# A change to a kernel

A Trainium2 kernel in raw Bass. Each change is traced through the code before it is run; then its result is given, and at the end why.

## The inputs

From the reference program:

~~~python
D_MODEL = 1024
BATCH = 1
SEQ = 256
DEPTH = 2
GRID_W = 64
CTX_LEN = 256
HEAD_DIM = 64
ROPE_THETA = 10000.0
NORM_EPS = 1e-6
NEG_INF = -1e30
A_HEADS = 8
A_KV_HEADS = 2
A_WINDOW = 128
A_BLOCK = 128
B_HEADS = 8
NA_ROWS = 8
NA_COLS = 16
NA_COL_BLOCK = 16
NA_BAND = 32
C_HEADS = 4
C_VDIM = 2 * HEAD_DIM
C_BLOCK = 128
PEER_HEADS = 8
PEER_KEYS = 128
PEER_TOPK = 16
PEER_QDIM = 256
N_EXPERTS = PEER_KEYS * PEER_KEYS
PEER_CHUNK = 128
A_Q_W = A_HEADS * HEAD_DIM
A_KV_W = A_KV_HEADS * HEAD_DIM
B_W = B_HEADS * HEAD_DIM
C_QK_W = C_HEADS * 2 * HEAD_DIM
C_V_W = C_HEADS * C_VDIM
IN_SPLITS = (A_Q_W, A_KV_W, A_KV_W, B_W, B_W, B_W, C_QK_W, C_QK_W, C_V_W, D_MODEL, D_MODEL, D_MODEL)
IN_W = 6912
kernel_name = "hybrid_dit_gqa_natten_diffattn_peer"
_drawn_inputs = setup_inputs
def setup_inputs(seed: int = 0) -> dict:
    key = jax.random.key(seed)
    ks = jax.random.split(key, 24)
    D = D_MODEL
    def nrm(k, shape, s):
        return jax.random.normal(k, shape, jnp.float32) * s
    return {
        "x": nrm(ks[0], (BATCH, SEQ, D), 1.0),
        "c": nrm(ks[1], (BATCH, D), 1.0),
        "ctx": nrm(ks[2], (BATCH, CTX_LEN, D), 1.0),
        "c_ctx": nrm(ks[3], (D,), 1.0),
        "w_mod": nrm(ks[4], (DEPTH, D, 6 * D), 0.5 * D ** -0.5),
        "b_mod": nrm(ks[5], (DEPTH, 6 * D), 0.01),
        "g_norm1": 1.0 + nrm(ks[6], (DEPTH, D), 0.05),
        "g_norm2": 1.0 + nrm(ks[7], (DEPTH, D), 0.05),
        "w_in": nrm(ks[8], (DEPTH, D, IN_W), D ** -0.5),
        "a_sink": nrm(ks[9], (DEPTH, A_HEADS), 0.5),
        "b_rpb": nrm(ks[10], (DEPTH, B_HEADS, 2 * NA_ROWS - 1, 2 * NA_COLS - 1), 0.1),
        "c_lambda": nrm(ks[11], (DEPTH, 4, HEAD_DIM), 0.1),
        "c_subln": 1.0 + nrm(ks[12], (DEPTH, C_V_W), 0.05),
        "w_branch_a": nrm(ks[13], (DEPTH, A_Q_W, D), A_Q_W ** -0.5),
        "w_branch_b": nrm(ks[14], (DEPTH, B_W, D), B_W ** -0.5),
        "w_branch_c": nrm(ks[15], (DEPTH, C_V_W, D), C_V_W ** -0.5),
        "w_out": nrm(ks[16], (DEPTH, D, D), D ** -0.5),
        "peer_wq": nrm(ks[17], (DEPTH, D, PEER_HEADS * PEER_QDIM), D ** -0.5),
        "peer_keys": nrm(ks[18], (DEPTH, PEER_HEADS, 2, PEER_KEYS, PEER_QDIM // 2), (PEER_QDIM // 2) ** -0.5),
        "peer_u": nrm(ks[19], (DEPTH, N_EXPERTS, D), D ** -0.5),
        "peer_v": nrm(ks[20], (DEPTH, N_EXPERTS, D), PEER_HEADS ** -0.5),
        "g_final": 1.0 + nrm(ks[21], (D,), 0.05),
    }
def setup_inputs(seed=0):
    import zlib
    import numpy as np
    out = dict(_drawn_inputs(seed))
    spreads = {}
    factors = {'b_mod': 3.599,
     'g_norm1': 3.926,
     'g_norm2': 2.738,
     'a_sink': 8.0,
     'b_rpb': 8.0,
     'c_lambda': 3.005,
     'c_subln': 4.996}
    for name, (base, spread) in spreads.items():
        noise = np.random.default_rng([zlib.crc32(name.encode()), seed]).standard_normal(out[name].shape)
        drawn = base * np.exp(spread * noise) if base else spread * noise
        out[name] = __import__('jax').numpy.asarray(drawn.astype(out[name].dtype))
    for name, factor in factors.items():
        out[name] = (out[name] * factor).astype(out[name].dtype)
    return out
~~~

## The kernel

This version passes the check below. Parts that the changes do not touch are left out, as marked.

~~~python
import math
from contextlib import ExitStack
import numpy as np
import concourse.bass as bass
from concourse import mybir
P = 128
D = 1024
DC = D // P
N_LAT = 256
N_CTX = 256
T = N_LAT + N_CTX
TT = T // P
DEPTH = 2
# ... lines 14 to 22 left out
LAM_INIT = [0.8 - 0.6 * math.exp(-0.3 * l) for l in range(DEPTH)]
# ... lines 24 to 26 left out
MOD_UNITS = 6 * DC
MOD_PAIRS = MOD_UNITS // 2
# ... lines 29 to 38 left out
MOD_PARTS = [(0, 0, MOD_FIRST), (0, MOD_FIRST, MOD_GROUPS), (1, 0, MOD_GROUPS // 2), (1, MOD_GROUPS // 2, MOD_GROUPS)]
# ... lines 40 to 47 left out
STREAMS = [[0], [0]]
PASSES = [(0, 0), (0, 1), (1, 0)]
RUN_UNIT = [0, 0, 0, FIRST_KEY]
# ... lines 51 to 53 left out
FRONT, CTX_Q, LAT_1, CTX_1 = range(4)
PROJ0, V0, V_HALF0 = [0], [0], [0]
for _e in range(4):
# ... lines 57 to 63 stand in the diff
BIASED = {}
for _l in range(DEPTH):
    for _n, (_, _s, _u, _q) in enumerate(STEPS[_l]):
        if _s == 0 and 4 <= _u < 8:
            BIASED[STEP0[_l] + _n] = len(BIASED)
# ... lines 69 to 91 left out
def spread(first, *runs):
    at = []
    for ticks, slots in runs:
        at += [first + k * slots // ticks for k in range(ticks)]
        first += slots
# ... lines 97 to 114 left out
RUNS, QKV_AT, MERGE_AT, WOUT_AT, WQ_AT = [], [], [], [], []
def _number():
    at, dram = 0, 0
# ... lines 118 to 124 left out
    first = MOD_PAIRS
# ... lines 126 to 147 left out
    first = dram
# ... lines 149 to 166 left out
C_G1, C_G2, C_BMOD, C_SUBLN = 0, DC, 2 * DC, 2 * DC + MOD_UNITS
C_LAYER = C_SUBLN + 4
# ... lines 169 to 171 left out
C_ALL = C_SINK + DEPTH * 8
K_IDENT, K_ONES, K_IOTA, K_ROT, K_SEL, K_FOLD, K_MASK, K_ALL = 0, 128, 256, 384, 512, 576, 640, 1152
def build(nc, x_in, small_in, lambda_in, const_in_dram, rope_in, bias_in, stream_in, experts_in, out):
# ... lines 175 to 181 left out
    with ctx:
# ... lines 183 to 187 left out
        small = sb("small", [P, C_ALL])
        const = sb("const", [P, K_ALL])
        cond = sb("cond", [P, DC, 32])
        modcs = [sb(f"modc{l}", [P, MOD_UNITS, 2]) for l in range(DEPTH)]
        gains = [[sb(f"a{l}{k}", [P, DC, 2]) for k in range(2)] for l in range(DEPTH)]
        stat = sb("stat", [P, 2, 12])
        lam = sb("lam", [P, 12])
        ps = ctx.enter_context(nc.psum_tensor("ps", [P, 8, 512], fp32))
        ident = const[:, K_IDENT:K_IDENT + P]
        ones = const[:, K_ONES:K_ONES + P]
# ... lines 198 to 211 left out
        def rounded_at(at, name, chunks, width, count=1):
            with ExitStack() as spot:
                if at:
                    spot.enter_context(nc.sbuf_tensor(name + "_before", [P, at], fp32))
                return [spot.enter_context(nc.sbuf_tensor(f"{name}{i}", [P, chunks, width], fp32r)) for i in range(count)]
        def split_at(at, name, chunks, width):
            return rounded_at(at, name, chunks, width, 2)
        DUP, ACCS, DOTS, ACTS, DIAG, INDEX, GATES, FREE = 16384, 20480, 21504, 21760, 22016, 22528, 23040, 23552
        F_BEST, F_PICK, F_WORK, F_NORM = FREE, FREE + 1024, FREE + 1808, FREE + 9856
        C_V, C_K, C_QY = FREE + 2320, FREE + 4624, FREE + 6928
# ... lines 222 to 232 stand in the diff
        def units(at, count):
            return words(at, count * N_LAT).rearrange("p (u t) -> p u t", u=count)
        def kept(at, chunks):
            return spare[:, at:at + chunks * N_LAT].rearrange("p (c t) -> p c t", c=chunks)
        h1_plain = units(L_H1, DC)
        h1c_plain, h2_plain = kept(0, DC), kept(0, DC)
        feat_lat_l = units(8192, NU), units(L_FEAT, NU)
        feat_ctx_l = units(C_K, NU - FIRST_KEY), units(4096, NU - FIRST_KEY)
        query_c, yt_c, m_c = units(C_QY, FIRST_KEY), units(C_QY, 12), units(C_K, DC)
        lambdas_sb = words(0, DEPTH * 4 * HD).rearrange("p (l d) -> p l d", l=DEPTH)
        def values_at(at, tiles):
            return (words(at, tiles * 128).rearrange("p (t c) -> p t c", t=tiles),
                    words(at + tiles * 128, tiles * 512).rearrange("p (t c) -> p t c", t=tiles),
                    words(at + tiles * 640, tiles * 512).rearrange("p (t c) -> p t c", t=tiles))
# ... lines 247 to 251 left out
        def squarely(at):
            return words(at, 2048).rearrange("p (b m k) -> p b m k", b=2, m=2)
        prob_l = squarely(15872), squarely(8704)
# ... lines 255 to 263 stand in the diff
                   spare[:, PAIR + 512:PAIR + 1024].rearrange("p (b t) -> p b t", b=2))
        prob_c, probt_c, prob_odd = [part.rearrange("p (m q k) -> p m q k", m=2, q=2) for part in (
            spare[:, PAIR:PAIR + 1024], spare[:, PAIR + 1024:PAIR + 2048], words(C_ODD, 1024))]
        probs_c = (prob_c, prob_odd)
        stat_c = words(C_RSTD + 8, 24).rearrange("p (w m q) -> p w m q", w=6, m=2)
        head_sq_c, sig_c = kept(PAIR + 1024, 4), kept(PAIR + 1024, 4)
        head_diag_c = spare[:, PAIR:PAIR + 1024].rearrange("p (h t k) -> p h t k", h=4, t=2)
        head_rstd_c = words(C_RSTD, 8).rearrange("p (h t) -> p h t", h=4)
        def norm_views(n):
            if n == 0:
                return (words(18944, T), words(19456, 2 * T).rearrange("p (b t) -> p b t", b=2),
                        words(20480, 2 * T).rearrange("p (b t) -> p b t", b=2))
# ... lines 276 to 281 left out
        dots, acts = words(DOTS, PICKS), words(ACTS, PICKS)
        diag = words(DIAG, DIAGS * HALF).rearrange("p (b k) -> p b k", b=DIAGS)
        index = words(INDEX, 512).bitcast(u32).rearrange("p (r n) -> p r n", r=2)
# ... lines 285 to 318 left out
        root_ready = sem("root_ready")
# ... lines 320 to 335 left out
        y_done = sem("y_done")
        y_copied = sem("y_copied")
        cn_sq = sem("cn_sq")
        cn_sum = sem("cn_sum")
        head_diag_ready = sem("head_diag_ready")
        head_spread = sem("head_spread")
        cn_ready = sem("cn_ready")
# ... lines 343 to 362 left out
        y_hi_ready = sem("y_hi_ready")
        y_lo_ready = sem("y_lo_ready")
# ... lines 365 to 384 left out
        def root_at(n=None, i=None):
            return (0, 2, 3, 5, 6, 7, 9, 10)[n] if n is not None else (1, 4, 8)[i]
# ... lines 387 to 434 left out
        def tile_of(t):
            return slice(t * P, (t + 1) * P)
# ... lines 437 to 446 left out
        def _(sp):
            sp.dma_start(small[:, :], small_in).then_inc(small_in_sem, 16)
# ... lines 449 to 471 left out
        def _(pe):
            mm = nc.tensor.matmul
# ... lines 474 to 486 left out
            def mod_columns(part, bank):
                l, first, end = MOD_PARTS[part]
# ... lines 489 to 494 left out
            def mod(part, banks):
                l, first, end = MOD_PARTS[part]
# ... lines 497 to 507 left out
            def sums(n):
# ... lines 509 to 647 left out
            def proj(e):
                p0, first = QKV_AT[e], RUN_UNIT[e]
# ... lines 650 to 702 left out
            def attention(l):
                steps = STEPS[l]
                def scores(n):
                    _, s, u, qt = steps[n]
                    a = STEP0[l] + n
# ... lines 708 to 711 left out
                    for m in range(2):
                        rows64 = slice(64 * m, 64 * m + 64)
                        query = feature(l, s, q)[rows64, qt * P:(qt + 1) * P]
                        for at, ks in enumerate([0, 1] if s == 0 else [1]):
                            last = mm(ps[:, 2 * (a % 2) + m, at * N_LAT:(at + 1) * N_LAT], query,
                                      feature(l, ks, k)[rows64, :], start=True, stop=True)
                    last.then_inc(scores_done, 1)
                def transposes(n):
                    _, s, u, qt = steps[n]
                    a = STEP0[l] + n
# ... lines 722 to 724 left out
                    for m in range(2 if u < 8 else 1):
                        for t in range(TT if s == 0 else 2):
                            last = nc.tensor.transpose(ps[:, 4 + m, t * P:(t + 1) * P],
                                                       prob_l[l][:, a % 2, m, t * P:(t + 1) * P], ident)
                    last.then_inc(probt_done, 1)
                def values(n):
                    _, s, u, qt = steps[n]
                    a = STEP0[l] + n
                    nt = TT if s == 0 else 2
                    pe.wait_ge(probt_copied, a + 1)
                    if a >= 2:
                        pe.wait_ge(y_copied, a - 1)
                    y = ps[:, 6 + a % 2, 0:P]
                    for m in range(2 if u < 8 else 1):
                        for t in range(nt):
                            tile = TT - nt + t
                            if u < 4:
                                v, at = value_tile(l, 0, tile)[:, 64 * m:64 * m + 64], slice(64 * m, 64 * m + 64)
# ... lines 743 to 747 left out
                            last = mm(y[at, :], v, probt_l[l][:, a % 2, m, t * P:(t + 1) * P],
                                      start=(t == 0), stop=(t == nt - 1))
                    last.then_inc(y_done, 1)
# ... lines 751 to 756 stand in the diff
                    if n + 2 < len(steps):
                        scores(n + 2)
# ... lines 759 to 775 stand in the diff
                for c in range(count):
                    b = MERGE_BLOCK[item] + c
                    if b % BLOCKS == 0:
                        wait_dense(p0 + b // BLOCKS)
# ... lines 780 to 801 stand in the diff
                pe.wait_ge(m_ready, DC * (l + 1))
                for j in range(DC):
                    if j % 2 == 0:
                        wait_dense(p0 + j // 2)
                    for c in range(DC):
                        last = mm3(ps[:, j, 0:n], dense_slot(p0, j * DC + c), [half[:, c, :] for half in m_out[l]],
                                   c == 0, c == DC - 1)
                    last.then_inc(wout_done, 1)
            def key_tile(r, tt, g):
# ... lines 811 to 820 left out
                for u in range(4 * g, 4 * g + 4):
                    last = mm(ps[:, key_bank(r, tt, g), (u % 4) * P:(u % 4 + 1) * P], pq[:, u, tt * P:(tt + 1) * P],
                              keys_r[r][:, u * P:(u + 1) * P], start=True, stop=True)
                last.then_inc(keys_done, 1)
            def context_query():
                p0 = QKV_AT[CTX_Q]
                for u in range(FIRST_KEY):
# ... lines 828 to 831 left out
                    for c in range(DC):
                        if u == 0:
                            pe.wait_ge(h_ready, 2 * DC + c + 1)
                        last = mm(ps[:, 2 + u % 2, 0:N_LAT], raw_slot(p0, u * DC + c), h1c_plain[:, c, :],
# ... lines 836 to 839 left out
            def context_attention():
# ... lines 841 to 863 left out
                def values(u):
                    a = CTX0 + u
                    pe.wait_ge(probt_copied, a + 1)
                    if u >= 1:
                        pe.wait_ge(y_copied, a)
# ... lines 869 to 880 left out
                    last.then_inc(y_done, 1)
# ... lines 882 to 893 left out
            def context_head_norm():
                yield
                for h in range(4):
                    pe.wait_ge(cn_sq, 4 + h + 1)
# ... lines 898 to 900 left out
                last.then_inc(cn_sum, 1)
                yield
                yield
                for h in range(4):
                    pe.wait_ge(head_diag_ready, 4 + h + 1)
                    mm(ps[:, 4 + h, 0:N_CTX], ones, head_diag_c[:, h, :, :].rearrange("p t k -> p (t k)"),
                       start=True, stop=True).then_inc(head_spread, 1)
# ... lines 908 to 910 left out
            def context_merge():
                p0 = MERGE_AT[1]
                for item in range(6 * DC):
                    branch = item % 6 // 2
                    if item == 0:
                        pe.wait_ge(cn_ready, 8)
# ... lines 917 to 919 left out
                    for c in range(count):
# ... lines 921 to 923 left out
                        src = h1c_plain[:, c, :] if item % 2 == 0 else yt_c[:, 4 * branch + c, :]
# ... lines 925 to 943 left out
            def spread_tokens(r, part, sources):
                tt, half = part // 2, part % 2
# ... lines 946 to 1055 left out
            def behind_lat():
                yield from wq_rest(0)
                pe.wait_ge(sides_found, 4)
                yield from sums(2)
# ... lines 1060 to 1065 left out
                yield from sums(3)
# ... lines 1067 to 1072 left out
            def behind_ctx():
# ... lines 1074 to 1078 left out
                yield from sums(4)
# ... lines 1080 to 1084 left out
                    pass
            pe.wait_ge(cond_ready, 1)
            at_once(sums(0))
# ... lines 1088 to 1095 stand in the diff
            wq(0)
            gather(0, idle(REST_TICKS), behind_lat())
            gather(1, picks_of_context(), behind_ctx())
            at_once(update(1, 1))
# ... lines 1100 to 1107 stand in the diff
            wq(2)
            gather(2, idle(REST_TICKS), behind_last())
            at_once(update(2, 1))
            at_once(sums(7))
        @block.scalar
        def _(act):
            act.dma_start(const[:, :], const_in_dram).then_inc(inputs_in, 16)
            act.dma_start(x[:, :, :], x_in).then_inc(inputs_in, 16)
            def root(at, of):
                act.wait_ge(inverse_ready, at + 1)
                nc.scalar.activation(of, of, ACT.Sqrt).then_inc(root_ready, 1)
            def split(d):
# ... lines 1120 to 1122 left out
                nc.scalar.activation(wt_hi[:, d % 2, :], ring[:, DENSE[d] % RING, :], ACT.Copy)\
                    .then_inc(dense_hi_ready, 1)
            def squares(n):
                need, c0, c1 = norm_x(n)
                sq = norm_views(n)[2]
                for c in range(DC):
# ... lines 1129 to 1139 left out
                    nc.scalar.activation(sq[:, c % 2, 0:c1 - c0], x[:, c, c0:c1], ACT.Square).then_inc(sq_ready, 1)
                    if c % 2 == 1:
                        yield
            def copy_row(part, g, bank):
                l, first, _ = MOD_PARTS[part]
# ... lines 1145 to 1148 left out
                nc.scalar.activation(mod_rows_l[l][:, at:at + 512], ps[:, bank, :], ACT.Copy).then_inc(mod_row_copied, 1)
            def copy_columns(part, bank):
                l, first, end = MOD_PARTS[part]
# ... lines 1152 to 1154 left out
                nc.scalar.activation(mod_raw[:, 4 * first:4 * end, :],
                                     ps[:, bank, 0:8 * (end - first)].rearrange("p (u s) -> p u s", s=2),
                                     ACT.Copy).then_inc(mod_cols_copied, 1)
            def mod(part, banks):
                l, first, end = MOD_PARTS[part]
# ... lines 1160 to 1202 left out
            def proj_both():
                row = MOD_FIRST
                mods = 2 * MOD_FIRST
                for k, (name, u) in enumerate(UNITS):
# ... lines 1207 to 1210 left out
                    else:
                        nc.scalar.activation(feature(0, 0, k), ps[:, k % 4, 0:N_LAT], ACT.Copy)
                        nc.scalar.activation(feature(0, 1, k), ps[:, k % 4, N_LAT:T], ACT.Copy).then_inc(proj_copied, 1)
# ... lines 1214 to 1252 left out
            def lat_high():
                act.wait_ge(dot_done, 2 * PICKS)
                nc.scalar.activation(h1_lat[0][:, :, :], h1_plain, ACT.Copy).then_inc(lat_hi_ready, 1)
            def attention(l):
                steps = STEPS[l]
                prob, probt = prob_l[l], probt_l[l]
                def exps(i):
                    _, s, u, qt = steps[i]
                    a = STEP0[l] + i
                    nk = T if s == 0 else N_CTX
# ... lines 1263 to 1272 left out
                def copy_probt(i):
                    _, s, u, qt = steps[i]
                    a = STEP0[l] + i
                    nk = T if s == 0 else N_CTX
                    m = 2 if u < 8 else 1
                    act.wait_ge(probt_done, a + 1)
                    if a >= 2:
# ... lines 1280 to 1299 stand in the diff
                    act.wait_ge(added, 2 * (DC * l + j + 1))
                    if j == 0:
                        act.wait_ge(y_lo_ready, 12 * (l + 1))
                    nc.scalar.activation(m_out[l][0][:, j, :], sig[:, (3 * j + 2) % 4, :], ACT.Copy).then_inc(m_hi_ready, 1)
# ... lines 1304 to 1322 left out
            def copy_tokens(r, part):
                tt, half = part // 2, part % 2
                act.wait_ge(tok_done, 4 * r + part + 1)
                if r and half == 0:
                    act.wait_ge(dot_done, (2 * r - 1 + tt) * HK)
                for s in range(2):
                    for j in range(2):
                        last = nc.scalar.activation(dup[HALF * j:HALF * (j + 1), tt, s, half * 512:(half + 1) * 512],
                                                    ps[HALF * s:HALF * (s + 1), tok_bank(r, part), :], ACT.Copy)
# ... lines 1332 to 1337 left out
            def copy_query(r, u):
                act.wait_ge(pq_done, 16 * r + u + 1)
                nc.scalar.activation(pq[:, u, :], ps[:, pq_bank(r, u), 0:N_LAT], ACT.Copy).then_inc(pq_copied, 1)
# ... lines 1341 to 1410 left out
            def context_attention():
# ... lines 1412 to 1423 left out
                def copy_probt(u):
# ... lines 1425 to 1427 left out
                    if u >= 1:
                        act.wait_ge(y_done, a)
# ... lines 1430 to 1439 left out
            def context_head_norm():
                act.wait_ge(y_copied, STEP0[1])
                for h in range(4):
                    nc.scalar.activation(head_sq_c[:, h, :], yt_c[:, 8 + h, :], ACT.Square).then_inc(cn_sq, 1)
# ... lines 1444 to 1488 left out
            nc.scalar.activation(cond[:, :, 0:2], small[:, C_COND:C_COND + 2 * DC].rearrange("p (c s) -> p c s", s=2),
# ... lines 1490 to 1493 left out
            nc.scalar.activation(identr[:, :], ident, ACT.Copy).then_inc(ident_ready, 1)
            at_once(squares(0))
            root(root_at(0), norm_views(0)[0])
# ... lines 1497 to 1499 left out
            split(dense(QKV_AT[0]))
            at_once(first_kinds)
            split(dense(QKV_AT[0]) + 1)
# ... lines 1503 to 1509 stand in the diff
            gather(0, rest_of_picks(0), behind_lat())
            gather(1, picks_of_context(), behind_ctx())
            act.wait_ge(keys_done, 16)
# ... lines 1513 to 1515 left out
            split(dense(QKV_AT[CTX_1]) + 1)
            at_once(norm(5, 1, 0, [1], h1_ctx[0]))
# ... lines 1518 to 1524 stand in the diff
            gather(2, rest_of_picks(2), behind_last())
            at_once(squares(7))
            root(root_at(7), norm_views(7)[0])
        @block.gpsimd
        def _(pool):
            def biases(l):
                for a, b in BIASED.items():
                    if (a >= STEP0[1]) != (l == 1):
# ... lines 1533 to 1539 left out
            def gather(r):
                for n in range(PICKS):
# ... lines 1542 to 1546 left out
                    nc.gpsimd.indirect_dma_start(
                        out=rows[:, m % SLOTS, :], out_offset=None, in_=experts_in,
                        in_offset=bass.IndirectOffsetOnAxis(ap=index[:, r % 2, n:n + 1], axis=0))\
# ... lines 1550 to 1561 left out
        def _(dve):
            v = nc.vector
            order = [0]
            def link(ins):
                order[0] += 1
                ins.then_inc(dve_order, 1)
                dve.wait_ge(dve_order, order[0])
# ... lines 1569 to 1571 left out
            def inverse(src, dst, count):
                link(v.tensor_scalar(dst, src, 1.0 / count, EPS, ALU.mult, ALU.add))
                v.reciprocal(dst, dst).then_inc(inverse_ready, 1)
# ... lines 1575 to 1582 left out
            def scale_shift(n, gain, streams, dst, pair=None):
# ... lines 1584 to 1587 left out
                dve.wait_ge(root_ready, root_at(n) + 1)
                def low(c):
# ... lines 1590 to 1608 left out
            def norm_plain(n, gain, s):
# ... lines 1610 to 1615 left out
                dve.wait_ge(root_ready, root_at(n) + 1)
                for c in range(DC):
                    if c >= 2:
                        dve.wait_ge(h_ready, e * DC + c - 1)
                    v.scalar_tensor_tensor(chunk[:, c % 2, :], x[:, c, c0:c0 + N_LAT], gain[:, c, s:s + 1], rstd,
                                           ALU.mult, ALU.mult).then_inc(scaled, 1)
# ... lines 1622 to 1644 left out
            def modulation(l, parts, ready, kinds):
# ... lines 1646 to 1648 left out
                first, end = kinds[0] * DC, (kinds[-1] + 1) * DC
# ... lines 1650 to 1724 left out
            def lat_low():
                dve.wait_ge(lat_hi_ready, 1)
                v.tensor_tensor(h1_lat[1][:, :, :], h1_plain, h1_lat[0][:, :, :], ALU.subtract).then_inc(lat_lo_ready, 1)
            def attention(l):
                steps = STEPS[l]
                prob, bias, yt = prob_l[l], bias_l[l], yt_l[l]
                sinks = small[:, C_SINK + 8 * l:C_SINK + 8 * (l + 1)]
                def maxima(i):
                    _, s, u, qt = steps[i]
# ... lines 1734 to 1738 left out
                    if s == 0 and u < 8:
                        if u < 4:
                            add = mask[:, qt, :].unsqueeze(1).to_broadcast([P, 2, N_LAT])
# ... lines 1742 to 1745 left out
                        link(v.tensor_tensor(ps[:, b:b + 2, 0:N_LAT], ps[:, b:b + 2, 0:N_LAT], add, ALU.add))
                    link(v.tensor_reduce(st[:, 0:2], ps[:, b:b + 2, 0:nk], AX.X, ALU.max))
                    if u < 4:
                        link(v.tensor_tensor(st[:, 0:2], st[:, 0:2], sinks[:, 2 * u:2 * u + 2], ALU.max))
                        v.tensor_tensor(st[:, 10:12], sinks[:, 2 * u:2 * u + 2], st[:, 0:2], ALU.subtract)
                    v.tensor_scalar(st[:, 2:4], st[:, 0:2], -1.0, None, ALU.mult).then_inc(max_ready, 1)
                def normalise(i):
                    _, s, u, qt = steps[i]
                    a = STEP0[l] + i
                    nk = T if s == 0 else N_CTX
                    st = stat[:, a % 2, :]
                    dve.wait_ge(exp_ready, a + 1)
                    if u < 4:
                        link(v.tensor_tensor(st[:, 4:6], st[:, 4:6], st[:, 6:8], ALU.add))
                    link(v.reciprocal(st[:, 8:10], st[:, 4:6]))
                    p0, p1 = prob[:, a % 2, 0, 0:nk], prob[:, a % 2, 1, 0:nk]
                    if u < 8:
                        v.tensor_scalar(p0, p0, st[:, 8:9], None, ALU.mult)
                        v.tensor_scalar(p1, p1, st[:, 9:10], None, ALU.mult).then_inc(prob_ready, 1)
                    else:
                        link(v.tensor_scalar(p1, p1, st[:, 9:10], lam[:, 8 + l:9 + l], ALU.mult, ALU.mult))
                        v.scalar_tensor_tensor(p0, p0, st[:, 8:9], p1, ALU.mult, ALU.add).then_inc(prob_ready, 1)
                def copy_y(i):
                    _, s, u, qt = steps[i]
                    a = STEP0[l] + i
# ... lines 1771 to 1776 stand in the diff
                        maxima(i + 1)
# ... lines 1778 to 1812 stand in the diff
                def m_low(j):
                    dve.wait_ge(m_hi_ready, DC * l + j + 1)
                    v.tensor_tensor(m_out[l][1][:, j, :], sig[:, (3 * j + 2) % 4, :], m_out[l][0][:, j, :], ALU.subtract)\
                        .then_inc(m_ready, 1)
                for item in range(6 * DC):
                    if item % 2 == 1:
# ... lines 1819 to 1823 left out
                        v.tensor_tensor(gated, ps[:, item % 8, 0:n], gated, ALU.mult).then_inc(prod_done, 1)
# ... lines 1825 to 1836 left out
                for j in range(DC):
                    dve.wait_ge(wout_done, DC * i + j + 1)
                    for at, s in enumerate(STREAMS[l]):
                        cols = slice(at * N_LAT, (at + 1) * N_LAT)
                        last = v.scalar_tensor_tensor(x[:, j, cols], ps[:, j, cols], modcs[l][:, 2 * DC + j, s:s + 1],
                                                      x[:, j, cols], ALU.mult, ALU.add)
                    last.then_inc(x_ready, 1)
            def top16(srcs, values, indices):
                copies = [work[:, k * P:k * P + src.shape[-1]] for k, src in enumerate(srcs)]
# ... lines 1846 to 1860 left out
            def sides_of(r, tt, g):
                dve.wait_ge(keys_done, 8 * r + 4 * tt + g + 1)
                units = range(4 * g, 4 * g + 4)
# ... lines 1864 to 1868 left out
            def picks_of(r, l, q):
                tt, g = q // 4, q % 4
                units = slice(4 * g, 4 * g + 4)
# ... lines 1872 to 1947 left out
            def context_attention():
                sinks = small[:, C_SINK:C_SINK + 8]
                def maxima(u):
                    a = CTX0 + u
                    most, minus, _, _, _, rest = [stat_c[:, w, :, :] for w in range(6)]
# ... lines 1953 to 1958 left out
                    v.tensor_scalar(minus, most, -1.0, None, ALU.mult).then_inc(max_ready, 1)
# ... lines 1960 to 1976 left out
                def copy_y(u):
                    dve.wait_ge(y_done, CTX0 + u + 1)
                    v.tensor_scalar(yt_c[:, u, :].rearrange("p (q t) -> p q t", q=2), ps[:, 6:8, 0:P],
                                    0.5 if u < 8 else 1.0, None, ALU.mult).then_inc(y_copied, 1)
# ... lines 1981 to 1989 left out
            def context_head_norm():
                yield
                yield
                dve.wait_ge(cn_sum, 2)
                inverse(ps[:, 4, 0:4 * TT].rearrange("p (h t) -> p h t", h=4)[:, :, 0:2], head_rstd_c, P)
                yield
                dve.wait_ge(root_ready, root_at(i=1) + 1)
                for h in range(4):
                    for t in range(2):
                        last = v.tensor_scalar(head_diag_c[:, h, t, :], ident, head_rstd_c[:, h, t:t + 1], None, ALU.mult)
                    last.then_inc(head_diag_ready, 1)
                yield
                for h in range(4):
                    dve.wait_ge(head_spread, 4 + h + 1)
                    link(v.scalar_tensor_tensor(yt_c[:, 8 + h, :], yt_c[:, 8 + h, :], small[:, C_SUBLN + h:C_SUBLN + h + 1],
                                                ps[:, 4 + h, 0:N_CTX], ALU.mult, ALU.mult))
                    v.tensor_scalar(yt_c[:, 8 + h, :], yt_c[:, 8 + h, :], 0.5 * (1.0 - LAM_INIT[0]), None, ALU.mult)\
                        .then_inc(cn_ready, 1)
                    if h % 2 == 1:
                        yield
            def context_merge():
                for k in range(MERGE_TICKS):
                    item = k - MERGE_LAG
                    if item >= 0 and item % 2 == 1:
# ... lines 2014 to 2018 left out
                        if b == 0:
                            v.scalar_tensor_tensor(m_c[:, j, :], gated, 1.0, value, ALU.add, ALU.mult).then_inc(prod_done, 1)
# ... lines 2021 to 2025 left out
            def context_out():
                yield
                for j in range(DC):
                    dve.wait_ge(wout_done, DC + j + 1)
                    v.scalar_tensor_tensor(x[:, j, N_LAT:T], ps[:, 2 + j % 2, 0:N_CTX], modcs[0][:, 2 * DC + j, 1:2],
                                           x[:, j, N_LAT:T], ALU.mult, ALU.add).then_inc(x_ready, 1)
# ... lines 2032 to 2093 left out
            modulation(0, 1, 1, range(0, 2))
            split(dense(QKV_AT[0]) + 1)
            at_once(scale_shift(0, gains[0][0], [0, 1], h1_0))
# ... lines 2097 to 2103 stand in the diff
            gather(0, rest_of_picks(0), behind_lat())
            gather(1, picks_of_context(), behind_ctx())
            at_once(update(1, 1))
            split(dense(QKV_AT[CTX_1]))
            split(dense(QKV_AT[CTX_1]) + 1)
            at_once(norm(5, gains[1][0], [1], h1_ctx))
# ... lines 2110 to 2116 stand in the diff
            gather(2, rest_of_picks(2), behind_last())
            at_once(update(2, 1))
            inverse_sums(7)
            dve.wait_ge(root_ready, root_at(7) + 1)
            for c in range(DC):
                last = v.scalar_tensor_tensor(final[:, c, :], x[:, c, 0:N_LAT], small[:, C_GF + c:C_GF + c + 1],
                                              norm_views(7)[0], ALU.mult, ALU.mult)
# ... lines 2124 to 2135 left out
def weight_stream(w_in, wa, wb, wc, w_out, wq, keys):
    at = np.concatenate([[0], np.cumsum(IN_SPLITS)])
# ... lines 2138 to 2145 left out
    for j in range(DC):
        cols = slice(j * P, (j + 1) * P)
        for gate, branch in ((9, wa), (10, wb), (11, wc)):
            out += [blocks(part[gate][:, cols]), blocks(branch[:, cols])]
# ... lines 2150 to 2194 left out
def kernel(**inputs):
# ... lines 2196 to 2201 left out
    small = []
# ... lines 2203 to 2206 left out
    small.append(np.repeat(sinks, P, axis=0))
# ... lines 2208 to 2230 left out
~~~

## The check

Each version is built for the chip and then run in the instruction-level simulator with its race detector on. The run must end, and the outputs must be finite and agree with the reference within bounds. A version can fail by a data race, a semaphore race, a deadlock, NaN or inf, wrong values, a read of memory that it has not written, or a refusal by the build. The simulator fills memory that was never written with NaN and refuses most reads of bytes that still belong to an earlier tile. The race detector takes semaphore waits and drains, with what follows from them, as order. Queue order serves between TensorE's matmuls and transposes, except in the row-tile case below; on another engine it does not order a compute instruction's write after an earlier compute instruction's read, whatever the distance. It also counts as data races, when nothing orders them, two engines on one PSUM bank and 32-partition quadrant, reads included; two matmuls from different row tiles of one tiling mode into one bank and quadrant; and two Pool instructions in which different Q7 cores both read or both write the same 16 partitions, the cores being counted from each operand's start partition. A wait on an engine's compute instruction covers its earlier compute instructions. Most reads of SBUF or PSUM bytes last written under another tensor's name are refused, padding included.

## Change 1, to the kernel above

~~~diff
--- before.py
+++ after.py
@@ -57,7 +57,11 @@
     PROJ0.append(PROJ0[-1] + RUN_COUNT[_e])
     V0.append(V0[-1] + (1 + 2 * RUN_TILES[_e] if RUN_TILES[_e] else 0))
     V_HALF0.append(V_HALF0[-1] + (2 if RUN_TILES[_e] else 0))
-STEPS = [[(l, s, u, qt) for s in STREAMS[l] for u in range(12) for qt in range(2)] for l in range(DEPTH)]
+UNIT_ORDER = [8, 9, 10, 11, 0, 1, 2, 3, 4, 5, 6, 7]
+STEPS = [[(l, s, u, qt) for s in STREAMS[l] for u in UNIT_ORDER for qt in range(2)] for l in range(DEPTH)]
+HEAD_SQUARES, HEAD_SUMS, HEAD_INVERSE, HEAD_ROOT, HEAD_DIAG, HEAD_SPREAD, HEAD_SCALE = 10, 11, 12, 13, 14, 15, 16
+Y_ORDER = [0, 1, 2, 3, 8, 9, 10, 11, 4, 5, 6, 7]
+Y_SPLIT = [18, 18, 19, 19, 20, 20, 21, 21, 22, 23]
 CTX_STEPS = list(range(12))
 CTX0 = len(STEPS[0])
 STEP0 = [0, CTX0 + len(CTX_STEPS)]
@@ -222,11 +226,17 @@
         F_PQ, C_ODD, C_RSTD = C_QY, FREE + 10000, FREE + 11024
         L_H1, L_FEAT, L_V = FREE, FREE + 2048, FREE + 7424
         L_ROWS = FREE + 2560
-        h1_0, m0, ys0 = split_at(0, "h10", DC, T), split_at(8192, "m0", DC, N_LAT), split_at(15872, "ys0", 12, N_LAT)
+        h1_0, m0 = split_at(0, "h10", DC, T), split_at(8192, "m0", DC, N_LAT)
         h1_lat = split_at(DUP, "h1_lat", DC, N_LAT)
-        h1_ctx, m1 = split_at(0, "h1_ctx", DC, N_LAT), split_at(0, "m1", DC, N_LAT)
-        ys1 = split_at(5120, "ys1", 12, N_LAT)
-        ys, h1, m_out = (ys0, ys1), (h1_0, h1_lat), (m0, m1)
+        h1_ctx, m1 = split_at(0, "h1_ctx", DC, N_LAT), split_at(8704, "m1", DC, N_LAT)
+        h1, m_out = (h1_0, h1_lat), (m0, m1)
+        Y_HIGH, Y_LOW, Y_REST = (C_QY, 0), (FREE, DOTS), (C_ODD, 3072)
+        y_high = [rounded_at(Y_HIGH[l], f"y{l}high", 12, N_LAT)[0] for l in range(DEPTH)]
+        y_first = [rounded_at(Y_LOW[l], f"y{l}first", 8, N_LAT)[0] for l in range(DEPTH)]
+        y_rest = [rounded_at(Y_REST[l], f"y{l}rest", 4, N_LAT)[0] for l in range(DEPTH)]
+        def y_halves(l, u):
+            low = y_first[l][:, (u + 4) % 12, :] if (u + 4) % 12 < 8 else y_rest[l][:, u - 4, :]
+            return y_high[l][:, u, :], low
         big = sb("att", [P, ATT])
         def words(at, count):
             return big[:, at:at + count]
@@ -255,9 +265,9 @@
         probt_l = squarely(17920), squarely(10752)
         bias_l = [words(at, 1024).rearrange("p (b m k) -> p b m k", b=2, m=2) for at in (22528, 20480)]
         yt_l = units(8192, 12), units(12800, 12)
-        head_sq_l = units(13568, 4), units(10752, 4)
-        head_diag_l = [words(at, 1024).rearrange("p (h t k) -> p h t k", h=4, t=2) for at in (14592, 11776)]
-        head_rstd_l = [words(at, 8).rearrange("p (h t) -> p h t", h=4) for at in (15616, 15872)]
+        head_sq_l = units(Y_LOW[0], 4), units(Y_LOW[1], 4)
+        head_diag_l = [words(at + 1024, 1024).rearrange("p (h t k) -> p h t k", h=4, t=2) for at in Y_LOW]
+        head_rstd_l = [words(at, 8).rearrange("p (h t) -> p h t", h=4) for at in (C_RSTD, 15872)]
         sig_l = units(12288, 4), units(4096, 4)
         rope_l = words(22016, 512), spare[:, PAIR:PAIR + 512]
         ropet_l = (words(21504, 512).rearrange("p (b t) -> p b t", b=2),
@@ -751,6 +761,20 @@
                 pe.wait_ge(proj_copied, PROJ0[4] if l else PROJ0[1])
                 pe.wait_ge(roped, (l + 1) * len(ROPED))
                 pe.wait_ge(v_copied, V0[4] if l else V0[1])
+                def head_sums():
+                    for h in range(4):
+                        pe.wait_ge(cn_sq, 8 * l + h + 1)
+                        for t in range(2):
+                            last = mm(ps[:, 7, P + 2 * h + t:P + 2 * h + t + 1], head_sq_l[l][:, h, tile_of(t)],
+                                      ones[:, 0:1], start=True, stop=True)
+                    last.then_inc(cn_sum, 1)
+                def head_spreads(first):
+                    for h in range(first, first + 2):
+                        pe.wait_ge(head_diag_ready, 8 * l + h + 1)
+                        if first:
+                            pe.wait_ge(cn_ready, 8 * l + h - 1)
+                        mm(ps[:, 6 + h % 2, N_LAT:T], ones, head_diag_l[l][:, h, :, :].rearrange("p t k -> p (t k)"),
+                           start=True, stop=True).then_inc(head_spread, 1)
                 scores(0)
                 scores(1)
                 for n in range(len(steps)):
@@ -759,17 +783,19 @@
                     transposes(n)
                     if n >= 1:
                         values(n - 1)
+                    if n == HEAD_SUMS:
+                        head_sums()
+                    if n in (HEAD_SPREAD, HEAD_SPREAD + 2):
+                        head_spreads(n - HEAD_SPREAD)
                 values(len(steps) - 1)
             def merge_item(l, item):
                 n, i = N_LAT, 2 * l
                 p0 = MERGE_AT[i]
                 branch = item % 6 // 2
-                if 4 <= item < 8:
-                    pe.wait_ge(cn_ready, 4 * i + item - 3)
                 if item >= 8:
                     pe.wait_ge(prod_done, 3 * DC * i + (item - 8) // 2 + 1)
-                if item in (1, 3, 5):
-                    pe.wait_ge(y_lo_ready, 12 * l + 4 * (branch + 1))
+                if item in (1, 3):
+                    pe.wait_ge(y_lo_ready, 12 * l + (4 if item == 1 else 12))
                 if item == 0 and l == 1:
                     pe.wait_ge(lat_lo_ready, 1)
                 count = DC if item % 2 == 0 else 4
@@ -780,22 +806,9 @@
                     if item % 2 == 0:
                         src = [half[:, c, 0:n] for half in h1[l]]
                     else:
-                        src = [half[:, 4 * branch + c, :] for half in ys[l]]
+                        src = y_halves(l, 4 * branch + c)
                     last = mm3(ps[:, item % 8, 0:n], dense_slot(p0, b), src, c == 0, c == count - 1)
                 last.then_inc(merge_done, 1)
-            def head_norm(l):
-                n, i = N_LAT, 2 * l
-                for h in range(4):
-                    pe.wait_ge(cn_sq, 4 * i + h + 1)
-                    for t in range(n // P):
-                        last = mm(ps[:, 4, h * TT + t:h * TT + t + 1], head_sq_l[l][:, h, t * P:(t + 1) * P],
-                                  ones[:, 0:1], start=True, stop=True)
-                last.then_inc(cn_sum, 1)
-                merge_item(l, 0)
-                for h in range(4):
-                    pe.wait_ge(head_diag_ready, 4 * i + h + 1)
-                    mm(ps[:, 4 + h, 0:n], ones, head_diag_l[l][:, h, :, :].rearrange("p t k -> p (t k)"),
-                       start=True, stop=True).then_inc(head_spread, 1)
             def w_out(l):
                 n, i = N_LAT, 2 * l
                 p0 = WOUT_AT[i]
@@ -1088,8 +1101,7 @@
             at_once(mod(0, (6, 7)))
             proj_both()
             attention(0)
-            head_norm(0)
-            for item in range(1, 6 * DC):
+            for item in range(6 * DC):
                 merge_item(0, item)
             w_out(0)
             at_once(sums(1))
@@ -1100,8 +1112,7 @@
             at_once(sums(5))
             at_once(proj(CTX_1))
             attention(1)
-            head_norm(1)
-            for item in range(1, 6 * DC):
+            for item in range(6 * DC):
                 merge_item(1, item)
             w_out(1)
             at_once(sums(6))
@@ -1280,20 +1291,30 @@
                         act.wait_ge(y_done, a - 1)
                     nc.scalar.activation(probt[:, a % 2, 0:m, 0:nk], ps[:, 4:4 + m, 0:nk], ACT.Copy)\
                         .then_inc(probt_copied, 1)
+                def head_squares():
+                    act.wait_ge(y_copied, STEP0[l] + 8)
+                    for h in range(4):
+                        nc.scalar.activation(head_sq_l[l][:, h, :], yt_l[l][:, 8 + h, :], ACT.Square).then_inc(cn_sq, 1)
+                def y_high_of(u):
+                    if u >= 8:
+                        act.wait_ge(cn_ready, 8 * l + u - 7)
+                    else:
+                        act.wait_ge(y_copied, STEP0[l] + 8 + 2 * (u + 1))
+                    nc.scalar.activation(y_halves(l, u)[0], yt_l[l][:, u, :], ACT.Copy).then_inc(y_hi_ready, 1)
                 exps(0)
                 for i in range(len(steps)):
                     if i + 1 < len(steps):
                         exps(i + 1)
                     copy_probt(i)
-            def head_norm(l):
-                act.wait_ge(y_copied, STEP0[l] + len(STEPS[l]))
-                for h in range(4):
-                    nc.scalar.activation(head_sq_l[l][:, h, :], yt_l[l][:, 8 + h, :], ACT.Square).then_inc(cn_sq, 1)
-                root(root_at(i=2 * l), head_rstd_l[l][:, :, :])
-                for u in range(12):
-                    if u >= 8:
-                        act.wait_ge(cn_ready, 8 * l + u - 7)
-                    nc.scalar.activation(ys[l][0][:, u, :], yt_l[l][:, u, :], ACT.Copy).then_inc(y_hi_ready, 1)
+                    if i == HEAD_SQUARES:
+                        head_squares()
+                    if i == HEAD_ROOT:
+                        root(root_at(i=2 * l), head_rstd_l[l][:, :, :])
+                    for u, at in zip(Y_ORDER, Y_SPLIT):
+                        if at == i:
+                            y_high_of(u)
+                for u in Y_ORDER[len(Y_SPLIT):]:
+                    y_high_of(u)
             def merge(l):
                 sig = sig_l[l]
                 def m_high(j):
@@ -1503,7 +1524,6 @@
             at_once(shifts(0, 0, 0, [0, 1], h1_0[0], norm_views(0)[1]))
             proj_both()
             attention(0)
-            head_norm(0)
             merge(0)
             at_once(norm_plain(1, 0, 3, 0, h2_plain))
             wq(0)
@@ -1518,7 +1538,6 @@
             at_once(proj(CTX_1))
             lat_high()
             attention(1)
-            head_norm(1)
             merge(1)
             at_once(norm_plain(6, 1, 3, 0, h2_plain))
             wq(2)
@@ -1771,6 +1790,28 @@
                     dve.wait_ge(y_done, a + 1)
                     t0 = s * N_LAT + qt * P
                     v.tensor_copy(yt[:, u, t0:t0 + P], ps[:, 6 + a % 2, 0:P]).then_inc(y_copied, 1)
+                head_rstd = head_rstd_l[l]
+                def head_inverse():
+                    dve.wait_ge(cn_sum, 2 * l + 1)
+                    inverse(ps[:, 7, P:P + 8].rearrange("p (h t) -> p h t", h=4), head_rstd, P)
+                def head_diag():
+                    dve.wait_ge(root_ready, root_at(i=2 * l) + 1)
+                    for h in range(4):
+                        for t in range(2):
+                            last = v.tensor_scalar(head_diag_l[l][:, h, t, :], ident, head_rstd[:, h, t:t + 1], None, ALU.mult)
+                        last.then_inc(head_diag_ready, 1)
+                def head_scale(first):
+                    for h in range(first, first + 2):
+                        dve.wait_ge(head_spread, 8 * l + h + 1)
+                        link(v.scalar_tensor_tensor(yt[:, 8 + h, :], yt[:, 8 + h, :],
+                                                    small[:, l * C_LAYER + C_SUBLN + h:l * C_LAYER + C_SUBLN + h + 1],
+                                                    ps[:, 6 + h % 2, N_LAT:T], ALU.mult, ALU.mult))
+                        v.tensor_scalar(yt[:, 8 + h, :], yt[:, 8 + h, :], 1.0 - LAM_INIT[l], None, ALU.mult)\
+                            .then_inc(cn_ready, 1)
+                def y_low_of(u):
+                    dve.wait_ge(y_hi_ready, 12 * l + Y_ORDER.index(u) + 1)
+                    v.tensor_tensor(y_halves(l, u)[1], yt[:, u, :], y_halves(l, u)[0], ALU.subtract)\
+                        .then_inc(y_lo_ready, 1)
                 maxima(0)
                 for i in range(len(steps)):
                     if i + 1 < len(steps):
@@ -1778,35 +1819,22 @@
                     normalise(i)
                     if i >= 2:
                         copy_y(i - 2)
+                    if i == HEAD_INVERSE:
+                        head_inverse()
+                    if i == HEAD_DIAG:
+                        head_diag()
+                    if i in (HEAD_SCALE, HEAD_SCALE + 2):
+                        head_scale(i - HEAD_SCALE)
+                    for u, at in zip(Y_ORDER, Y_SPLIT):
+                        if at + 1 == i:
+                            y_low_of(u)
                 copy_y(len(steps) - 2)
                 copy_y(len(steps) - 1)
-            def head_norm(l):
-                n, i = N_LAT, 2 * l
-                yt, head_rstd = yt_l[l], head_rstd_l[l]
-                def y_low(u):
-                    dve.wait_ge(y_hi_ready, 12 * l + u + 1)
-                    v.tensor_tensor(ys[l][1][:, u, :], yt[:, u, :], ys[l][0][:, u, :], ALU.subtract)\
-                        .then_inc(y_lo_ready, 1)
-                tiles = n // P
-                dve.wait_ge(cn_sum, i + 1)
-                sums = ps[:, 4, 0:4 * TT].rearrange("p (h t) -> p h t", h=4)[:, :, 0:tiles]
-                inverse(sums, head_rstd[:, :, 0:tiles], P)
-                dve.wait_ge(root_ready, root_at(i=i) + 1)
-                for h in range(4):
-                    for t in range(tiles):
-                        last = v.tensor_scalar(head_diag_l[l][:, h, t, :], ident, head_rstd[:, h, t:t + 1], None, ALU.mult)
-                    last.then_inc(head_diag_ready, 1)
-                for u in range(4):
-                    y_low(u)
-                for h in range(4):
-                    dve.wait_ge(head_spread, 4 * i + h + 1)
-                    link(v.scalar_tensor_tensor(yt[:, 8 + h, 0:n], yt[:, 8 + h, 0:n],
-                                                small[:, l * C_LAYER + C_SUBLN + h:l * C_LAYER + C_SUBLN + h + 1],
-                                                ps[:, 4 + h, 0:n], ALU.mult, ALU.mult))
-                    v.tensor_scalar(yt[:, 8 + h, 0:n], yt[:, 8 + h, 0:n], 1.0 - LAM_INIT[l], None, ALU.mult)\
-                        .then_inc(cn_ready, 1)
-                for u in range(4, 12):
-                    y_low(u)
+                for u, at in zip(Y_ORDER, Y_SPLIT):
+                    if at + 1 >= len(steps):
+                        y_low_of(u)
+                for u in Y_ORDER[len(Y_SPLIT):]:
+                    y_low_of(u)
             def merge(l):
                 n, i = N_LAT, 2 * l
                 sig = sig_l[l]
@@ -2097,7 +2125,6 @@
             proj_both()
             modulation(0, 2, 2, range(2, 6))
             attention(0)
-            head_norm(0)
             merge(0)
             at_once(norm_plain(1, gains[0][1], 0))
             first_picks(0)
@@ -2110,7 +2137,6 @@
             at_once(proj(CTX_1))
             lat_low()
             attention(1)
-            head_norm(1)
             merge(1)
             at_once(norm_plain(6, gains[1][1], 0))
             first_picks(2)
~~~

### Trace

1. The diff in its order.
 - `UNIT_ORDER` puts heads 8..11 at steps 0..7, heads 0..3 at 8..15, heads 4..7 at 16..23. New tick constants 10..16, `Y_ORDER`, `Y_SPLIT`.
 - Split `ys` tensors become `y_high`, `y_first`, `y_rest`; `m1` moves from 0 to 8704.
 - `head_sq_l`, `head_diag_l`, `head_rstd_l` move.
 - PE: `head_sums` (bank 7, columns 128..135) and `head_spreads` (banks 6 and 7, columns 256..511) run inside attention; `merge_item` waits change; PE `head_norm` goes.
 - ACT: squares, root and `y_high_of` run inside attention; its `head_norm` goes.
 - DVE: inverse, diag, scale and `y_low_of` run inside attention; its `head_norm` goes. The calls are removed.

2. Step order. `BIASED` enumerates `STEPS`, so heads 4..7 get steps 16..23, still in the order 4, 5, 6, 7. `STEP0[1]` is 24 + 12 = 36, even, so the parity of `a` equals that of `n` in both layers. `normalise(0)` now uses `lam` at once; the lines that make `lam` are left out, so nothing rests on it.

3. Space and overlap, layer 0. `y_high` spans C_QY = 30480 to 33552, `y_rest` 33552 to 34576, and `head_rstd` starts at 34576. `y_first` spans 23552 to 25600, with `head_sq` on its first 1024 words and `head_diag` on the last 1024. Does a low half overwrite live diagonals? Heads 0..3 take slots 4..7, the diagonal bytes. The first such write is `y_low_of(0)` at DVE trip 19. `head_scale(2)` at trip 18 has waited `head_spread` 4, so PE's reads are over. The squares were read before `cn_sum`, which DVE waited on at trip 12. Closed.

4. Layer 1. `y_high` is 0..3072, `y_rest` 3072..4096, `sig` 4096..5120, `y_first` 21504..23552 behind bias 20480..21504. `m1` covers 8704..12800, which is the prob and probt area, dead by the merge. `head_rstd` at 15872 follows `yt` 12800..15872. No overlap is seen among the printed ranges.

5. Deadlock. ACT trip 10 waits `y_copied` 8, from `copy_y(7)` at DVE trip 9. PE gives `cn_sum` at n = 10; DVE inverts at 12; ACT roots at 14; DVE makes diagonals at 14; PE spreads at 15; DVE scales at 16. PE's second spread at 17 waits `cn_ready` 2 from DVE 16. ACT trip 20 waits `cn_ready` 1 and 2, trip 21 waits 3 and 4, from DVE trip 18. `y_high_of(4)` at 22 waits `y_copied` 18, from `copy_y(17)` at trip 19. DVE's tail handles 5, 6, 7 after the last `copy_y`. No cycle appears.

6. Counts. `cn_sq`, `head_diag_ready`, `head_spread` and `cn_ready` used 4·i with i = 2l, the same as 8l now. `y_hi_ready` follows `Y_ORDER.index(u) + 1`: heads 0..3 give 1..4, heads 8..11 give 5..8, heads 4..7 give 9..12. The merge wait of 4 for item 1 covers heads 0..3, and 12 for item 3 covers the rest. The removed `cn_ready` wait for merge items 4..7 guarded banks 4..7 against the old spreads. The new readers are in banks 6 and 7, and merge item 3's `y_lo_ready` wait of 12 comes after all DVE attention work. Consistent.

7. PSUM sharing: is bank 7 free when `head_sums` writes it? At PE trip n = 10 the order is `scores(12)`, `transposes(10)`, `values(9)`, `head_sums`. `values(9)` writes `ps[:, 6 + a % 2, 0:P]`, which is bank 7, after waiting `y_copied` ≥ 8, so `copy_y` 0..7 are over. Then `head_sums` writes `ps[:, 7, P + 2 * h + t:...]`, the same bank on all 128 partitions. Its only wait is `cn_sq` 1..4.
 DVE's `copy_y(9)` reads `ps[:, 7, 0:P]` after `y_done` ≥ 10. That increment comes from `values(9)`, before `head_sums`, so it does not order the read after the sums.

8. Does `cn_sq` order it the other way? ACT's `head_squares` waits `y_copied` ≥ 8 and follows `copy_probt(10)`, which needs `transposes(10)` (`probt_done` 11) and `y_done` 9. The transposes need the probabilities of `normalise(10)` on DVE trip 10. `copy_y(9)` is on trip 11, after `normalise(11)`. So this chain reaches DVE trip 10 at most, and `copy_y(9)` stays outside it. In the other direction, DVE first waits for the sums at `head_inverse`, trip 12, after `copy_y(9)`. No printed wait orders the two accesses. The columns differ, but the Trainium skill's PSUM page says two engines on one bank and quadrant collide even at disjoint columns. The check counts that as a data race.

9. The neighbours repeat it. `head_inverse` at DVE trip 12 reads bank 7 columns 128..135 after `copy_y(10)`. PE's `values(11)` at n = 12 writes bank 7 after only `y_copied` ≥ 10, met by `copy_y(9)`; the inverse's read is later in DVE's queue and is not covered. At n = 15 `head_spreads(0)` follows `values(14)` in bank 6, and `copy_y(14)` reads bank 6 after `y_done` 15. The diagonals come from DVE trip 14, after `copy_y(12)`, so neither `copy_y(14)` against bank 6 nor `copy_y(13)` against bank 7 is ordered. `head_scale(0)` at trip 16 reads bank 6, while `values(16)` at n = 17 waits `y_copied` 15, which `copy_y(14)`, earlier in trip 16, meets.

10. Operand legality. `inverse` reads one PSUM tensor into SBUF; `scalar_tensor_tensor` takes one PSUM input; the spread output is 256 fp32 columns inside one bank. Legal.

11. Weighing. Memory placement, counts and wait cycles hold in the printed lines. The bank sharing does not: `head_sums` against `copy_y(9)` lacks order by construction, first met in layer 0 at step 10, and several like it follow. The forecast is a data race in PSUM. Left-out waits could matter only in scores, transposes and exps, all of which precede the sums and could not wait on `copy_y(9)`, since that copy needs `values(9)` later in PE's queue.

Verdict before the run: it fails with a data race (chance of passing: 4 in 100).

### Result

The version failed with a data race.

~~~text
PsumBankConflict: PSUM bank conflict (core 0): PE WRITE(ps) and the earlier DVE READ(ps) both use PSUM bank 7, partitions 0-31, and nothing orders them: the earlier instruction is DVE instruction #200 and engine PE is only synchronized with DVE instructions through #199.
Prior Instruction I-19977 : DVE TensorCopy wait:S[y_done]>=10 out=[dt.float32@att_set+8320:[[34688, 128], [1, 128]]] in=[dt.float32@ps_set+3584:[[4096, 128], [1, 128]]]  update:S[y_copied]++1
Current Instruction I-1734 :  PE Matmult wait:S[cn_sq]>=1 out=[dt.float32@ps_set+3712:[[4096, 128], [1, 1]]] in=[dt.float32@const_set+128:[[1152, 128], [1, 1]], dt.float32@att_set+23552:[[34688, 128], [1, 128]]] start_tensor_calc=True stop_tensor_calc=True tile_size=(128, 128) tile_position=(0, 0) 
~~~

## Trying a fix

Step 7 found this fault: the matmul on `cn_sq` is `head_sums`, and DVE #200 is `copy_y(9)` in bank 7. Step 9 names the siblings. PE must wait before `head_sums` and each `head_spreads`, and before `values` reuses a bank that `head_inverse` or `head_scale` still reads.

~~~diff
--- before.py
+++ after.py
@@ -782,6 +782,12 @@
                         scores(n + 2)
                     transposes(n)
+                    if n == HEAD_INVERSE:
+                        pe.wait_ge(inverse_ready, root_at(i=2 * l) + 1)
+                    if n in (HEAD_SCALE, HEAD_SCALE + 2):
+                        pe.wait_ge(cn_ready, 8 * l + n - HEAD_SCALE + 2)
                     if n >= 1:
                         values(n - 1)
+                    if n in (HEAD_SUMS, HEAD_SPREAD, HEAD_SPREAD + 2):
+                        pe.wait_ge(y_copied, STEP0[l] + n)
                     if n == HEAD_SUMS:
                         head_sums()
~~~

At n = 10, 15 and 17 PE waits for every issued `values` to be copied; at 12, 16 and 18 it waits for the inverse or scale. DVE reaches those points with scores up to n + 2 and the finished `values`, so no cycle appears. The risks are left-out waits, the new step order against the biases and `lam`, and space that left-out code uses. A pass is likelier than not. Chance of passing: 73 in 100.

The patched version passed the check.

The run confirms that the waits order every PSUM pair the check met, with no cycle; the patched version was not run on a chip. It cures the fault. The forecast's "At n = 10" is false: `HEAD_SUMS` is 11. There `y_copied` also covers `copy_y(10)` in bank 6, one copy more than bank 7 needs. PE gives up the overlap with those copies. No run tested the waits one by one.

## Why change 1 failed

The deciding rule, from the check and the Trainium skill's PSUM page, is that two engines may not touch one bank and quadrant at once, even at disjoint columns. The old sums went to bank 4, which `copy_y` does not read, and ACT waited for all of the layer's copies before the squares.

On a chip an overlap raises an error and can give wrong data; whether this pair overlaps is not run.

The trace in hindsight. Step 7 decided it, with the right pair but the wrong trip.

- Steps 5, 7: "cn_sum at n = 10", "At PE trip n = 10". `HEAD_SUMS` is 11; the sums follow `values(10)`, whose wait is `y_copied` 9.
- Step 5: "ACT roots at 14". `HEAD_ROOT` is 13.
- Step 8: "reaches DVE trip 10 at most" holds for the `cn_sq` chain that it follows, but PE's own queue reaches further before the sums: #199 directly precedes `copy_y(9)`, on trip 11.
- Step 11: "at step 10" is 11; "later in PE's queue" is false, since `values(9)` precedes `transposes(11)`.

In step 9, `head_scale(0)` against `values(16)` is likely ordered: `transposes(17)` comes first, though its wait is left out. The pair that needs a wait there is `head_scale(0)`'s read of bank 7 for h = 1 against `values(15)` at n = 16. Step 9's other pairs stand by the code, though no run reported them; the patched version orders them. The first result settles step 11's doubt about left-out waits for this pair.

To carry over. When extra matmuls are put into a double-buffered PSUM pipeline, list the other engine's last access to that bank before them, find a wait that covers it, and do the same for the next matmul into the bank against each new read. Read each tick constant by its position in the tuple before placing the trip.
